# A change to a kernel

A Trainium2 kernel in Tile. Each change is traced through the code before it is run; then its result is given, and at the end why.

## The inputs

From the reference program:

~~~python
D_MODEL = 1024
BATCH = 1
SEQ = 128
DEPTH = 1
DEC_BATCH = 1
DEC_SEQ = 1024
PAST_LEN = 128
GRID_W = 64
POOL_GROUPS = 4
POOL_GROUP_WIDTH = 128
POOL_WIDTH = POOL_GROUPS * POOL_GROUP_WIDTH
POOL_WINDOWS = (2, 4, 8, 16)
LRU_WIDTH = D_MODEL
LRU_HEADS = 16
LRU_HEAD_DIM = LRU_WIDTH // LRU_HEADS
CONV_WIDTH = 4
CONV_LEFT = 2
LRU_C = 8.0
N_EXPERTS = 16
EXPERT_FF = 2048
CAPACITY_FACTOR = 2
N_MOD = 6
IN_WIDTH = POOL_WIDTH + LRU_WIDTH + 2 * D_MODEL
EPS = 1e-6
kernel_name = 'hybrid_pool_rglru_ecmoe_diffusion_step'
_drawn_inputs = setup_inputs
def setup_inputs(seed: int = 0) -> dict:
    key = jax.random.key(seed)
    ks = jax.random.split(key, 32)
    f32 = jnp.float32
    D, P, R, H, Dh, E, F = D_MODEL, POOL_WIDTH, LRU_WIDTH, LRU_HEADS, LRU_HEAD_DIM, N_EXPERTS, EXPERT_FF
    def nrm(k, shape, s):
        return jax.random.normal(k, shape, f32) * s
    a0 = jax.random.uniform(ks[19], (DEPTH, 2, R), f32, 0.9, 0.999)
    return {
        'x_prompt': nrm(ks[0], (BATCH, SEQ, D), 1.0),
        'x_sample': nrm(ks[1], (DEC_BATCH, DEC_SEQ, D), 1.0),
        'state_lru': nrm(ks[2], (DEC_BATCH, DEPTH, 2, R), 0.5),
        'c': nrm(ks[3], (DEC_BATCH, D), 1.0),
        'c_ctx': nrm(ks[4], (D,), 1.0),
        'norm1_g': 1.0 + nrm(ks[5], (DEPTH, D), 0.02),
        'norm2_g': 1.0 + nrm(ks[6], (DEPTH, D), 0.02),
        'final_g': 1.0 + nrm(ks[7], (D,), 0.02),
        'w_mod': nrm(ks[8], (DEPTH, D, N_MOD * D), 0.5 * D ** -0.5),
        'b_mod': nrm(ks[9], (DEPTH, N_MOD * D), 0.02),
        'w_in': nrm(ks[10], (DEPTH, D, IN_WIDTH), D ** -0.5),
        'pool_w': nrm(ks[11], (DEPTH, POOL_GROUPS, POOL_GROUP_WIDTH, POOL_GROUP_WIDTH), POOL_GROUP_WIDTH ** -0.5),
        'pool_scale': 1.0 + nrm(ks[12], (DEPTH, P), 0.02),
        'conv_w': nrm(ks[13], (DEPTH, CONV_WIDTH, R), CONV_WIDTH ** -0.5),
        'conv_b': nrm(ks[14], (DEPTH, R), 0.02),
        'lru_wr': nrm(ks[15], (DEPTH, 2, H, Dh, Dh), Dh ** -0.5),
        'lru_br': nrm(ks[16], (DEPTH, 2, R), 0.02),
        'lru_wi': nrm(ks[17], (DEPTH, 2, H, Dh, Dh), Dh ** -0.5),
        'lru_bi': nrm(ks[18], (DEPTH, 2, R), 0.02),
        'lru_lambda': jnp.log(a0) - jnp.log1p(-a0),
        'w_br_pool': nrm(ks[20], (DEPTH, P, D), P ** -0.5),
        'w_br_lru': nrm(ks[21], (DEPTH, R, D), R ** -0.5),
        'w_out': nrm(ks[22], (DEPTH, D, D), D ** -0.5),
        'router_w': nrm(ks[23], (DEPTH, D, E), D ** -0.5),
        'exp_w1': nrm(ks[24], (DEPTH, E, D, F), D ** -0.5),
        'exp_w3': nrm(ks[25], (DEPTH, E, D, F), D ** -0.5),
        'exp_w2': nrm(ks[26], (DEPTH, E, F, D), F ** -0.5),
    }
def setup_inputs(seed=0):
    import zlib
    import numpy as np
    out = dict(_drawn_inputs(seed))
    spreads = {}
    factors = {'state_lru': 6.698,
     'norm1_g': 3.91,
     'norm2_g': 8.0,
     'final_g': 7.812,
     'pool_scale': 8.0,
     'lru_br': 8.0,
     'lru_bi': 7.358,
     'conv_b': 3.486}
    for name, (base, spread) in spreads.items():
        noise = np.random.default_rng([zlib.crc32(name.encode()), seed]).standard_normal(out[name].shape)
        drawn = base * np.exp(spread * noise) if base else spread * noise
        out[name] = jnp.asarray(drawn.astype(out[name].dtype))
    for name, factor in factors.items():
        out[name] = (out[name] * factor).astype(out[name].dtype)
    return out
~~~

## The kernel

This version passes the check below. Parts that the changes do not touch are left out, as marked.

~~~python
from contextlib import ExitStack
import concourse.bass as bass
import concourse.tile as tile
from concourse import mybir
from concourse._compat import with_exitstack
from concourse.masks import make_identity
F32 = mybir.dt.float32
F32R = mybir.dt.float32r
BF16 = mybir.dt.bfloat16
I32 = mybir.dt.int32
U32 = mybir.dt.uint32
AF = mybir.ActivationFunctionType
OP = mybir.AluOpType
AX = mybir.AxisListType
PSUM = bass.MemoryType.PSUM
DRAM = bass.MemoryType.DRAM
P = 128
D = 1024
# ... lines 19 to 24 stand in the diff
NCH = T // CH
PW = 512
KP = PW // P
E = 16
FF = 2048
KF = FF // P
CAP = 128
PCAP = 16
S = CAP + PCAP
# ... lines 34 to 37 left out
GW = 64
WINDOWS = (2, 4, 8, 16)
@with_exitstack
def hybrid_step_kernel(ctx: ExitStack, tc: tile.TileContext, x_prompt, x_sample, state_lru, c, c_ctx,
# ... lines 42 to 45 left out
    V, A, G, PE, SY = nc.vector, nc.scalar, nc.gpsimd, nc.tensor, nc.sync
    def x_rows(i):
        return x_prompt[0] if i == 0 else x_sample[0, (i - 1) * P:i * P, :]
    const = ctx.enter_context(tc.tile_pool(name="const", bufs=1))
    dram = ctx.enter_context(tc.tile_pool(name="dram", bufs=1, space=DRAM))
    tpp = ctx.enter_context(tc.tile_pool(name="tpp", bufs=2, space=PSUM))
    ctx.enter_context(tc.manual_schedule())
    def tp_tile():
        return tpp.tile([P, 512], F32, name="tp")
# ... lines 55 to 58 left out
    rows_d = dram.tile([8, D], F32, name="rows_d")
    hn_d = dram.tile([SL, D], F32, name="hn_d")
    hp_d = dram.tile([SP, D], F32, name="hp_d")
    x3_d = dram.tile([SL, D], F32, name="x3_d")
# ... lines 63 to 65 left out
    big = p1.enter_context(tc.tile_pool(name="big", bufs=1))
    pst = ExitStack()
# ... lines 68 to 83 stand in the diff
    for nm, ap, n in (("state", state_lru, 16), ("bm", b_mod, 48), ("ps", pool_scale, 4)):
        IB[nm] = ofs
        G.dma_start(par_b[ofs:ofs + n], flat(ap, n))
        ofs += n
    n_b = ofs
    col_a = const.tile([P, P], F32, name="col_a")
    col_b = const.tile([P, P], F32, name="col_b")
# ... lines 91 to 101 left out
    def softplus():
        A.activation(l_a, lamc, AF.Abs)
        A.activation(l_e, l_a, AF.Exp, scale=-1.0)
        V.tensor_scalar(l_z, l_e, 2.0, None, op0=OP.add)
        V.reciprocal(l_z, l_z)
        V.tensor_tensor(l_z, l_e, l_z, op=OP.mult)
        V.tensor_tensor(l_q, l_z, l_z, op=OP.mult)
        V.tensor_scalar(l_a, l_q, 1.0 / 17.0, 1.0 / 15.0, op0=OP.mult, op1=OP.add)
        for n in (13, 11, 9, 7, 5, 3, 1):
            V.tensor_tensor(l_a, l_a, l_q, op=OP.mult)
            V.tensor_scalar(l_a, l_a, 1.0 / n, None, op0=OP.add)
        V.tensor_tensor(l_a, l_a, l_z, op=OP.mult)
        V.tensor_scalar(l_e, lamc, -1.0, 0.0, op0=OP.mult, op1=OP.max)
        V.scalar_tensor_tensor(l_a, l_a, 2.0, l_e, op0=OP.mult, op1=OP.add)
        V.tensor_scalar(pk, l_a, 8.0, None, op0=OP.mult)
        V.tensor_scalar(nk, l_a, -8.0, None, op0=OP.mult)
# ... lines 118 to 121 left out
        def go(s, which=(0, 1)):
# ... lines 123 to 133 left out
    modc = const.tile([P, 3, 2, 16], F32, name="modc")
    s1 = const.tile([P, 2, KD], F32, name="s1")
    modcol = const.tile([P, 8, KD], F32, name="modcol")
    st_c = const.tile([P, 2, KD], F32, name="st_c")
    ss1 = const.tile([P, NT], F32, name="ss1")
    ss2 = const.tile([P, NT], F32, name="ss2")
    ss3 = const.tile([P, NT], F32, name="ss3")
    rs1, go1 = rms(ss1, "a", NT)
# ... lines 142 to 150 stand in the diff
        h, l = hi, lo
        if len(sh) == 2:
            h = hi[:, :sh[0] * sh[1]].rearrange("p (a b) -> p a b", a=sh[0])
            l = lo[:, :sh[0] * sh[1]].rearrange("p (a b) -> p a b", a=sh[0])
        A.copy(h, raw)
        eng.tensor_tensor(l, raw, h.bitcast(F32), op=OP.subtract)
        return h, l
# ... lines 158 to 162 left out
        PE.matmul(out, whi, xhi, start=first, stop=False)
        PE.matmul(out, whi, xlo, start=False, stop=False)
        PE.matmul(out, wlo, xhi, start=False, stop=last)
    hn_hi = big.tile([P, KD, T], F32R, name="hn_hi", tag="H1")
    hn_lo = big.tile([P, KD, T], F32R, name="hn_lo", tag="H2")
    wm = w_mod[0]
    pmod = ExitStack()
    mrp = pmod.enter_context(tc.tile_pool(name="mrp", bufs=1, side="right"))
# ... lines 171 to 174 left out
        tv = t[:, :4 * na].rearrange("p (a r) -> p a r", r=4)
        bm = col_b[:, IB["bm"] + g * 16 + a0:IB["bm"] + g * 16 + a0 + na]
        mtmp = mrp.tile([P, na, 2], F32, name="mtmp", bufs=2)
        V.tensor_tensor(mtmp, tv[:, :, 0:2], bm[:, :, None].to_broadcast([P, na, 2]), op=OP.add)
        V.tensor_tensor(modc[:, g, :, a0:a0 + na].rearrange("p z a -> p a z"), tv[:, :, 2:4], mtmp, op=OP.add)
    seq = []
# ... lines 181 to 184 left out
    for j in range(2, 6):
        seq += [("g1", j), ("bp", j)]
    seq += [("g1", 6), ("g1", 7), ("bp", 6), ("bp", 7)]
# ... lines 188 to 196 stand in the diff
    need = []
    for i, (kind, j) in enumerate(seq):
        if kind == "m":
# ... lines 200 to 208 stand in the diff
            need.append((i, w[:, c0:c0 + P], KP if kind == "bp" else KD, P))
    raws, spl = {}, {}
    issued = [0]
    def issue(n):
# ... lines 213 to 219 stand in the diff
    def do_split(n):
# ... lines 221 to 231 stand in the diff
        hi, lo = w
        cs = slice(ch * CH, (ch + 1) * CH)
# ... lines 234 to 237 left out
    def dense(w, kt, xh, xl):
        a3 = acc_tile()
        for ch in range(NCH):
            dense_chunk(a3, w, kt, xh, xl, ch)
        return a3
    p0 = ExitStack()
    xsp = p0.enter_context(tc.tile_pool(name="xsp", bufs=1))
# ... lines 245 to 287 stand in the diff
                kk = 4 * h + k
# ... lines 289 to 383 stand in the diff
    p0.close()
    pst.close()
    psg = ExitStack()
    sgp = psg.enter_context(tc.tile_pool(name="sgp", bufs=2))
# ... lines 388 to 394 stand in the diff
    graw = lp.tile([P, 4, P], F32, name="graw")
    G.memset(graw, 0.0)
# ... lines 397 to 408 left out
        V.tensor_scalar(vc, vpad[:, 2:2 + LT], ca("cw", 16 + j), ca("cb", j), op0=OP.mult, op1=OP.add)
        for k, o in ((0, 0), (1, 1), (3, 3)):
            V.scalar_tensor_tensor(vc, vpad[:, o:o + LT], ca("cw", 8 * k + j), vc, op0=OP.mult, op1=OP.add)
# ... lines 412 to 414 left out
        G.tensor_tensor(vlo, vc, vhi.bitcast(F32), op=OP.subtract)
# ... lines 416 to 418 left out
        V.tensor_tensor(glo, graw, ghi.bitcast(F32), op=OP.subtract)
# ... lines 420 to 476 left out
    PADL = 16 * 80
    PADT = PADL + 144
    pool_sb = {}
    def pool_setup():
        dp = pdp.enter_context(tc.tile_pool(name="dp", bufs=1, reuse_waits="tile"))
# ... lines 482 to 484 left out
        pp = pool_sb["pool"] = ppk.enter_context(tc.tile_pool(name="pp", bufs=1, reuse_waits="tile"))
# ... lines 486 to 492 left out
        pool_sb["icp"] = icp = pp.tile([P, 4, P], F32, name="icp")
# ... lines 494 to 503 left out
        pool_sb["pwh"] = pp.tile([P, 4, P], F32R, name="pwh")
        pool_sb["pwl"] = pp.tile([P, 4, P], F32R, name="pwl")
    def pool_evac(g, a3):
        pp, ppad = pool_sb["pool"], pool_sb["pad"]
        lat = ppad[:, :PADL].rearrange("p (r c) -> p r c", c=80)[:, :, 8:8 + GW]
        pro = ppad[:, PADL + 8:PADL + 8 + SP]
        A.copy(pro, a3[:, 0, :SP])
# ... lines 511 to 516 stand in the diff
            nx = bufs[n % 2]
            l, r = (1, 0) if n == 0 else (1 << (n - 1), 1 << (n - 1))
            V.tensor_tensor(nx[:, a + l:b - r], cur[:, a:b - r - l], cur[:, a + l + r:b], op=OP.add)
            cur, a, b = nx, a + l, b - r
        pl = bufs[(g + 1) % 2][:, :T]
        cl = cur[:, :PADL].rearrange("p (r c) -> p r c", c=80)[:, :, 8:8 + GW]
        cp = cur[:, PADL + 8:PADL + 8 + SP]
        pll = pl[:, SP:].rearrange("p (r c) -> p r c", c=GW)
# ... lines 525 to 532 stand in the diff
            V.tensor_tensor(pwl, pwr, pwh.bitcast(F32), op=OP.subtract)
        ph = pp.tile([P, T], F32R, name="ph", tag="ph")
        plo = pp.tile([P, T], F32R, name="plo")
        V.tensor_copy(ph, pl)
        V.tensor_tensor(plo, pl, ph.bitcast(F32), op=OP.subtract)
        pool_sb[g] = (pl, ph, plo)
    def pool_mm(g):
        pl, ph, plo = pool_sb[g]
        a3 = acc_tile()
        for ch in range(NCH):
            cs = slice(ch * CH, (ch + 1) * CH)
            mm3(a3[:, ch, :CH], pool_sb["pwh"][:, g, :], pool_sb["pwl"][:, g, :], ph[:, cs], plo[:, cs], True, True)
        A.activation(pl.rearrange("p (a b) -> p a b", a=3), a3[:, :, :CH], AF.Copy, scale=cb("ps", g))
        V.tensor_copy(pool_sb["yh"][:, g, :], pl)
        G.tensor_tensor(pool_sb["yl"][:, g, :], pl, pool_sb["yh"][:, g, :].bitcast(F32), op=OP.subtract)
    mod_ps = {}
    def mod_block(q, h, w):
        t = mod_ps.setdefault(q, tp_tile() if h == 0 else None)
        hi, lo = w
        for k in range(4):
            kk = 4 * h + k
            PE.matmul(t[:, :256], cond[:, kk, :], hi[:, k, :], start=kk == 0, stop=False)
            PE.matmul(t[:, :256], cond[:, kk, :], lo[:, k, :], start=False, stop=kk == KD - 1)
        if h:
            mrow = mrp.tile([4, 256], F32, name="mrow", bufs=2)
# ... lines 558 to 576 stand in the diff
        sto = mrp.tile([64, P], F32, name="mr", bufs=1)[:16]
        A.copy(sto, t[:16, :P])
        SY.dma_start(new_state.rearrange("a b z (j q) -> (a b z j) q", q=P), sto)
# ... lines 580 to 584 left out
    late = []
# ... lines 586 to 591 left out
        a3 = dense(spl.pop(("g2", j)), KD, hn_hi, hn_lo)
# ... lines 593 to 602 left out
    for i in range(HEAD + 2, len(seq)):
# ... lines 604 to 610 left out
        if kind == "bl" and j == 0:
            mg_hi = pool_sb["dp"].tile([P, KD, T], F32R, name="mg_hi", tag="D")
# ... lines 613 to 619 stand in the diff
        if kind == "bp":
            a3 = dense(w, KP, pool_sb["yh"], pool_sb["yl"])
        elif kind == "bl":
            a3 = acc_tile()
            hi, lo = w
            parts = [(y_hi, (hi, lo)), (y_lo, (hi,))]
            for n, (y, ws) in enumerate(parts[::-1] if j == KD - 1 else parts):
                for ch in range(NCH):
                    cs = slice(ch * CH, (ch + 1) * CH)
# ... lines 629 to 632 left out
        else:
            a3 = dense(w, KD, hn_hi, hn_lo)
        for f in late:
            f()
        late = []
        if kind == "v":
            v_evac(a3)
            gates(j - 1)
            conv(j)
            do_split(i + 5)
# ... lines 643 to 649 stand in the diff
                scans(KD - 2)
                gates(KD - 1)
                do_split(i + 5)
                gates_rest(KD - 1)
            if j == 3:
                ppk.close()
                yhp = pyh.enter_context(tc.tile_pool(name="yhp", bufs=1, reuse_waits="tile"))
# ... lines 657 to 694 left out
    def row(r):
        return bass.AP(tensor=rows_d.tensor, offset=rows_d.offset + r * D, ap=[[0, P], [1, D]])
    pyh.close()
    wop = pyh.enter_context(tc.tile_pool(name="wop", bufs=1, reuse_waits="tile"))
# ... lines 699 to 733 left out
    acc2 = pw.enter_context(tc.tile_pool(name="acc2", bufs=6, space=PSUM, reuse_waits="tile"))
    g1r, mrows = [wo_g[:, KD * D:(KD + 1) * D].bitcast(F32), wop.tile([P, D], F32, name="g1r1")], {}
    for z in range(2):
        G.dma_start(g1r[z], row(z))
    x2s = {}
    for i in (1, 2):
        x2s[i] = sgp.tile([P, T], F32, name="sg")[:, :D]
# ... lines 741 to 745 left out
    route = ctx.enter_context(tc.tile_pool(name="route", bufs=1, side="right"))
    x2p = route.tile([P, D], F32, name="x2p")
    lg = route.tile([P, NT, E], F32, name="lg")
# ... lines 749 to 752 left out
    lgi = route.tile([P, E], I32, name="lgi")
# ... lines 754 to 766 left out
    rk = prk.enter_context(tc.tile_pool(name="rk", bufs=1, side="right", reuse_waits="tile"))
    ptk = ExitStack()
    tk = ptk.enter_context(tc.tile_pool(name="tk", bufs=2, side="right", reuse_waits="tile"))
# ... lines 770 to 789 left out
        mrows[z] = [tk.tile([P, D], F32, name=f"s2r{z}", bufs=1),
                    tk.tile([P, D], F32, name="t2r", bufs=1) if z else rk.tile([P, D], F32, name="t2r0", tag="arow")]
# ... lines 792 to 797 left out
        x2s[8] = tk.tile([P, D], F32, name="x2l", tag="s2r0", bufs=1)
# ... lines 799 to 802 left out
        hs = slice(h * 512, (h + 1) * 512)
# ... lines 804 to 809 left out
        ks = range(KD)
# ... lines 811 to 828 left out
        PE.matmul(out, xhi, whi, start=first, stop=False)
        PE.matmul(out, xlo, whi, start=False, stop=False)
        PE.matmul(out, xhi, wlo, start=False, stop=last)
    hns, hts, lts = {}, {}, {}
    def norm2_a(i):
        hns[i] = tk.tile([P, D], F32, name="hn", bufs=2)
        A.activation(hns[i], x2s[i], AF.Square, accum_out=ss2[:, i:i + 1])
# ... lines 836 to 870 left out
        V.tensor_reduce(m, l, axis=AX.X, op=OP.max)
# ... lines 872 to 875 left out
        V.tensor_reduce(m, l, axis=AX.X, op=OP.add)
# ... lines 877 to 880 left out
    wins = rk.tile([P, 8, 7], F32, name="wins")
    rank = rk.tile([P, 8], F32, name="rank")
    upto = route.tile([P, P], BF16, name="upto")
    ones = route.tile([P, P], BF16, name="ones")
# ... lines 885 to 887 left out
    def constants():
        G.iota(iof, pattern=[[1, P]], base=1, channel_multiplier=0, allow_small_or_imprecise_dtypes=True)
        G.iota(iop, pattern=[[0, 1]], base=1, channel_multiplier=1, allow_small_or_imprecise_dtypes=True)
# ... lines 891 to 897 stand in the diff
            for j in range(8):
                G.memset(bits[:, n, j:j + 1], j << (27 - 3 * n))
        G.memset(th, 0.0)
        G.memset(met, 1.0)
        V.tensor_scalar(tri, iof, iop, None, op0=OP.is_lt)
        V.tensor_scalar(upto, iof, iop, None, op0=OP.is_ge)
# ... lines 904 to 909 left out
    arow = None
    def first_row(a, b):
        nonlocal arow
        if a == 0:
            arow = rk.tile([P, SL], F32, name="arow")
        t = tp_tile()
        for i in range(a, b):
# ... lines 917 to 937 stand in the diff
        G.tensor_copy(p[:, :, :, 0], l)
        G.tensor_tensor(r, l, p[:, :, :, 0], op=OP.subtract)
# ... lines 940 to 955 left out
    def list_make(pool, e, hot):
        t = tp_tile()
        for i in range(8):
# ... lines 959 to 967 stand in the diff
        V.tensor_tensor(lgv[:, e:e + 1], c[:, 0:1], c[:, 6:7], op=OP.add)
    pval = route.tile([E, PCAP], F32, name="pval")
    pidx = route.tile([E, PCAP], U32, name="pidx")
# ... lines 971 to 973 left out
    pa_ = rk.tile([E, P], F32, name="pa")
# ... lines 975 to 1000 left out
        V.tensor_scalar(pgf, pgf, 1.0, None, op0=OP.add)
    def part_ranks(i0, i1, a, b, c):
        for i in range(i0, i1):
            first_rank(i, a, b, c)
# ... lines 1005 to 1042 left out
    ew = pe.enter_context(tc.tile_pool(name="ew", bufs=1, reuse_waits="tile"))
    chunks = []
    for e in range(E):
        for fb in range(4):
# ... lines 1047 to 1052 left out
    NC = len(chunks)
    RB, HB, AH, GQ, GH = 5, 6, 4, 1, 1
    M0 = 3
# ... lines 1056 to 1065 stand in the diff
            hl[n] = (ew.tile([P, 8, 256], F32R, name="hi", bufs=HB), ew.tile([P, 8, 256], BF16, name="lo", bufs=HB))
            A.copy(hl[n][0], raw[n])
    def split_lo(n, m=6):
        if 0 <= n < NC:
            hi, lo = hl[n]
            r = raw.pop(n)
# ... lines 1072 to 1080 stand in the diff
            split_hi(nxt[0])
            nxt[0] += 1
            while nxt[1] < nxt[0] - lag:
                split_lo(nxt[1], m)
                nxt[1] += 1
    def x_fetch(src, idx, tag="xg"):
        xg = ew.tile([P, D], F32, name="xg", tag=tag, bufs=2 if tag == "rows" else 1)
        G.indirect_dma_start(out=xg, out_offset=None, in_=src,
                             in_offset=bass.IndirectOffsetOnAxis(ap=idx, axis=0))
        return xg
# ... lines 1091 to 1125 stand in the diff
    def search():
        for n in range(10):
            V.tensor_tensor(cand, bits[:, n, :, None].to_broadcast([P, 8, E]),
# ... lines 1129 to 1141 left out
        V.tensor_tensor(gt, l8, tb, op=OP.is_gt)
        V.tensor_tensor(eq, l8, tb, op=OP.is_equal)
# ... lines 1144 to 1155 left out
        V.scalar_tensor_tensor(stb, stb, float(CAP), stb, op0=OP.is_le, op1=OP.mult)
        V.tensor_tensor(slo, sta, stb, op=OP.add)
        yield
    g2r = ep.tile([P, D], F32, name="g2r")
# ... lines 1160 to 1165 left out
    xps = {}
    def prompt_cols(g, pg):
        xps[g] = ep.tile([P, KD, P], F32, name="xp", tag="xp")
# ... lines 1169 to 1175 left out
    def x_parts(xf, eng=G):
        x2 = ep.tile([P, KD, 2 * S], F32R, name="x2")
        xb = ep.tile([P, KD, S], BF16, name="xb")
# ... lines 1179 to 1182 left out
    def first_x(xg):
        x2 = ep.tile([P, KD, 2 * S], F32R, name="x2")
        xb = ep.tile([P, KD, S], BF16, name="xb")
# ... lines 1186 to 1200 stand in the diff
    def products(ws, x2, xb, first, last, step=None):
        for a, w, k0 in ws:
# ... lines 1203 to 1218 left out
        return acc3.tile([P, 2, 512], F32, name="ac")
# ... lines 1220 to 1227 left out
        G.indirect_dma_start(out=x3_d[:, :], out_offset=bass.IndirectOffsetOnAxis(ap=lgi[:, e:e + 1], axis=0),
                             in_=rows, in_offset=None, compute_op=OP.add)
    sq4 = ep.tile([P, 8, 3], F32, name="sq4")
    last = {}
# ... lines 1232 to 1239 left out
        cs = slice(d0 * P, d1 * P)
# ... lines 1241 to 1253 left out
        cs = slice(d0 * P, d1 * P)
# ... lines 1255 to 1269 left out
        G.indirect_dma_start(out=x3_d.rearrange("r (h d) -> (r h) d", h=2),
                             out_offset=bass.IndirectOffsetOnAxis(ap=lgi2, axis=0),
                             in_=rows, in_offset=None, compute_op=OP.add)
# ... lines 1273 to 1287 left out
    def finish_prompt(g):
# ... lines 1289 to 1302 left out
        for h in range(2):
            hs = slice(h * 512, (h + 1) * 512)
            t = tp_tile()
            PE.matmul(t, oh, pr[:, hs], start=True, stop=True)
# ... lines 1307 to 1314 stand in the diff
    for e in range(E):
        x2, xb = X.pop(e)
# ... lines 1317 to 1319 left out
        for fb in range(4):
            hs = []
            for w in range(2):
                h = ep.tile([P, 4, S], F32, name=f"h{w}")
                for q in range(0, 2, GQ):
# ... lines 1325 to 1328 left out
                    for i in range(GQ):
                        sums(aa[i], h[:, 2 * (q + i):2 * (q + i) + 2])
                        base += 1
                        if (e, fb, w, q + i) == (0, 3, 1, 0):
                            for _ in find:
                                pass
                            hot = list_hot(ep, V, 1, slo[:, :, 1])
                        if (fb, w, q + i) != (3, 1, 1):
                            ahead(base + AH, M0 if e == 0 else 6)
# ... lines 1338 to 1343 stand in the diff
                if prev is not None and fb == 0 and w == 0:
                    finish(*prev)
                    prev = None
# ... lines 1347 to 1353 stand in the diff
                if e == 7 and (fb, w) == (3, 1):
                    prompt_cols(1, pgr)
# ... lines 1356 to 1367 left out
        ot = ep.tile([P, KD, S], F32, name="ot")
        if e % 8 == 0:
            yps[e // 8] = ep.tile([P, KD, P], F32, name="yps")
# ... lines 1371 to 1415 left out
        o = ew.tile([P, 8, 256], F32R, name="hi", bufs=HB).rearrange("p a b -> p (a b)")[:, :D].bitcast(F32)
# ... lines 1417 to 1447 left out
    junk = ew.tile([P, 8, 256], F32R, name="hi", bufs=HB).rearrange("p a b -> p (a b)")[:, :D].bitcast(F32)
    A.activation(junk, x2p, AF.Square, accum_out=ss3[:, 0:1])
# ... lines 1450 to 1457 left out
def kernel(**inputs):
# ... lines 1459 to 1465 left out
    for name in _INS:
        a = _np.ascontiguousarray(inputs[name])
        arrays[f"in_{name}_dram"] = a
        args.append(nc.dram_tensor(f"in_{name}_dram", a.shape, _mybir.dt.from_np(a.dtype), kind="ExternalInput").ap())
    for i, (shape, dtype) in enumerate(_OUTS):
        dt = _mybir.dt.from_np(_np.dtype(dtype))
        args.append(nc.dram_tensor(f"out_{i}_dram", shape, dt, kind="ExternalOutput").ap())
# ... lines 1473 to 1476 left out
~~~

## The check

Each version is built for the chip and then run in the instruction-level simulator with its race detector on. The run must end, and the outputs must be finite and agree with the reference within bounds. A version can fail by a data race, a semaphore race, a deadlock, NaN or inf, wrong values, a read of memory that it has not written, or a refusal by the build. The simulator fills memory that was never written with NaN and refuses most reads of bytes that still belong to an earlier tile. Tile gives a tile its slot at its first write; tiles of one tag take their slots in the order in which the code first writes them, while other ready work may be reordered; a deadlock over slots is found when the kernel is built.

## Change 1, to the kernel above

~~~diff
--- before.py
+++ after.py
@@ -19,6 +19,12 @@
 KD = D // P
 SP = 128
 SL = 1024
+NGT = 2
+G0, G1, GX, G2 = 3, 8, 9, 15
+FL, FM = 0, 0
+AG = (0, 6, 8, 10, 12, 14)
+DP = (1, 3, 5, 7)
+GM = range(12, 22)
 T = SP + SL
 NT = T // P
 CH = 384
@@ -68,16 +74,17 @@
     ini = pst.enter_context(tc.tile_pool(name="ini", bufs=1))
     ident = const.tile([P, P], F32, name="ident")
     make_identity(nc, ident)
+    zer = ini.tile([P, P], F32, name="zer")
+    V.memset(zer, 0.0)
     par_a = ini.tile([P, P], F32, name="par_a")
     par_b = ini.tile([P, P], F32, name="par_b")
     def flat(ap, n):
         return bass.AP(tensor=ap.tensor, offset=ap.offset, ap=[[P, n], [1, P]])
     IA, ofs = {}, 0
-    for nm, ap, n in (("c", c, 8), ("ctx", c_ctx, 8), ("n1", norm1_g, 8), ("n2", norm2_g, 8),
-                                     ("cw", conv_w, 32), ("cb", conv_b, 8), ("br", lru_br, 16),
-                                     ("bi", lru_bi, 16), ("lam", lru_lambda, 16)):
+    for nm, ap, n in (("n1", norm1_g, 8), ("n2", norm2_g, 8), ("cw", conv_w, 32), ("cb", conv_b, 8),
+                      ("br", lru_br, 16), ("bi", lru_bi, 16), ("lam", lru_lambda, 16)):
         IA[nm] = ofs
-        (A if nm in ("c", "ctx", "n1", "n2") else G).dma_start(par_a[ofs:ofs + n], flat(ap, n))
+        (A if nm in ("n1", "n2", "cb") else G).dma_start(par_a[ofs:ofs + n], flat(ap, n))
         ofs += n
     n_a = ofs
     IB, ofs = {}, 0
@@ -142,9 +149,11 @@
     rs2, go2 = rms(ss2, "b", NT)
     rs3, go3 = rms(ss3, "c", NT)
     pa = ExitStack()
-    acc = pa.enter_context(tc.tile_pool(name="acc", bufs=2, space=PSUM))
+    acc = pa.enter_context(tc.tile_pool(name="acc", bufs=1, space=PSUM))
+    turn = [0]
     def acc_tile():
-        return acc.tile([P, 3, 512], F32, name="a3")
+        turn[0] += 1
+        return acc.tile([P, 3, 512], F32, name="a3", tag=f"a3{(turn[0] + 1) % 2}")
     def split(raw, to=None, eng=V):
         hi, lo = to if to else [wp.tile([P, 1024], F32R, name=n) for n in ("hi", "lo")]
         sh = list(raw.shape[1:])
@@ -188,9 +197,9 @@
     full = [("v", 0), ("v", 1), ("g2", 0), ("g2", 1)]
     for n, jb in enumerate(seq[4:]):
         full.append(jb)
-        if n < 32:
+        if n < 32 - 2 * NGT:
             full.append(("m", n))
-    head = [("a", n) for n in range(8)] + [("v", 0), ("v", 1)] + [("a", n) for n in range(8, 16)]
+    head = [("a", n) for n in range(4)] + [("v", 0), ("v", 1)] + [("a", n) for n in range(4, 16)]
     seq = head + full[2:] + [("bl", j) for j in range(8)]
     HEAD, AR = len(head), 6
     first = {"v": 512, "p": 0, "g1": 1536, "g2": 2560, "bp": 0, "bl": 0}
@@ -200,9 +209,9 @@
             q, h = divmod(j, 2)
             need.append((i, wm[h * 512:(h + 1) * 512, 2048 + q * 256:2048 + (q + 1) * 256], 4, 256))
         elif kind == "a":
-            g, k = divmod(j, 8)
-            need.append((i, wm[k * P:(k + 1) * P, :2 * D].rearrange("p (z f) -> p z f", z=2)
-                         [:, :, g * 512:(g + 1) * 512], 2, 512))
+            g, h = divmod(j, 4)
+            need.append((i, wm[2 * h * P:2 * (h + 1) * P, :2 * D].rearrange("(k p) (z f) -> p k z f", p=P, z=2)
+                         [:, :, :, g * 256:(g + 1) * 256], 2, 512))
         else:
             w = w_br_pool[0] if kind == "bp" else w_br_lru[0] if kind == "bl" else w_in[0]
             c0 = first[kind] + j * P
@@ -213,7 +222,11 @@
         while issued[0] < min(n, len(need)):
             i, w, kt, nc_ = need[issued[0]]
             v = raw_tile(i)[:, :kt * nc_].rearrange("p (k f) -> p k f", k=kt)
-            SY.dma_start(v, w if seq[i][0] == "a" else w.rearrange("(k p) f -> p k f", p=P))
+            if seq[i][0] == "a":
+                for k in range(2):
+                    SY.dma_start(v[:, k].rearrange("p (z f) -> p z f", z=2), w[:, k])
+            else:
+                SY.dma_start(v, w.rearrange("(k p) f -> p k f", p=P))
             raws[i] = v
             issued[0] += 1
     done_split = [0]
@@ -221,11 +234,11 @@
         while done_split[0] < min(n, len(seq)):
             i = done_split[0]
             issue(i + 1)
-            if i < 8 and i % 2:
+            if seq[i][0] == "a" and seq[i][1] in DP:
                 spl[seq[i]] = raws.pop(i)
             else:
-                spl[seq[i]] = split(raws.pop(i), vsp[seq[i][1]] if seq[i] in head[8:10] else None,
-                                    G if seq[i][0] == "a" and i % 2 else V)
+                spl[seq[i]] = split(raws.pop(i), vsp[seq[i][1]] if seq[i] in head[4:6] else None,
+                                    G if (seq[i][0] == "a" and seq[i][1] in AG) or seq[i] == ("v", 1) or (seq[i][0] == "m" and seq[i][1] in GM) else V)
             done_split[0] += 1
             issue(i + (AR if i + AR < HEAD else 3))
     def dense_chunk(a3, w, kt, xh, xl, ch, hook=None):
@@ -245,43 +258,34 @@
     xs = xsp.tile([P, NT + 3, D], F32, name="xs")
     junk = xsp.tile([P, D], F32, name="junk")
     vsp = [[xsp.tile([P, 1024], F32R, name=f"v{n}{j}") for n in ("h", "l")] for j in range(2)]
+    SY.dma_start(junk[:KD, :P], flat(c_ctx, KD))
+    SY.dma_start(junk[KD:2 * KD, :P], flat(c, KD))
     for i in range(NT):
         SY.dma_start(xs[:, i + 3, :], x_rows(i))
     issue(AR)
-    def sq1(g):
-        for i in range(3 * g, 3 * g + 3):
+    def sq1(a, b):
+        for i in range(a, b):
             A.activation(junk, xs[:, i + 3, :], AF.Square, accum_out=ss1[:, i:i + 1])
     def norm1(g):
         for i in range(3 * g, 3 * g + 3):
             V.tensor_scalar(xs[:, i + 3, :], xs[:, i + 3, :], rs1[:, i:i + 1], None, op0=OP.mult)
-    zer = ini.tile([P, P], F32, name="zer")
-    G.memset(zer, 0.0)
     cond = mrp.tile([P, KD, P], F32R, name="cond")
     for k in range(KD):
         V.tensor_copy(cond[:, k, :], zer)
-    sq1(0)
-    sq1(1)
-    go1(slice(0, 6))
-    norm1(0)
-    norm1(1)
-    tpa = tp_tile()
-    PE.transpose(tpa[:, :n_a], par_a[:n_a], ident[:n_a, :n_a])
-    A.copy(col_a[:, :n_a], tpa[:, :n_a])
-    tpb = tp_tile()
-    PE.transpose(tpb[:, :n_b], par_b[:n_b], ident[:n_b, :n_b])
-    V.tensor_copy(col_b[:, :n_b], tpb[:, :n_b])
     sil = mrp.tile([P, 2, KD], F32, name="sil")
-    A.activation(sil[:, 0, :], col_a[:, IA["ctx"]:IA["ctx"] + KD], AF.Silu)
-    A.activation(sil[:, 1, :], col_a[:, IA["c"]:IA["c"] + KD], AF.Silu)
-    sil4 = mrp.tile([P, KD, 4], F32, name="sil4")
-    G.memset(sil4, 0.0)
+    sil4 = const.tile([P, KD, 4], F32, name="sil4")
+    V.memset(sil4, 0.0)
+    tpc = tp_tile()
+    PE.transpose(tpc[:, :2 * KD], junk[:2 * KD, :P], ident[:2 * KD, :2 * KD])
+    A.activation(sil, tpc[:, :2 * KD].rearrange("p (z k) -> p z k", z=2), AF.Silu)
+    A.activation(sil4[:, 0, :1], zer[:, :1], AF.Sqrt)
     for z in range(2):
         V.tensor_copy(cond[:, :, z], sil[:, z, :])
         V.tensor_copy(sil4[:, :, z], sil[:, z, :])
     for z in range(2):
         V.tensor_tensor(cond[:, :, 2 + z], sil[:, z, :], cond[:, :, z].bitcast(F32), op=OP.subtract)
     xv = xs[:, :NT].rearrange("p i d -> p (i d)").rearrange("p (g k t) -> p k g t", g=3, k=KD)
-    def x_cols1(g, h):
+    def x_cols1(g, h, eng):
         t = acc_tile()
         for i in range(3):
             for k in range(4):
@@ -289,95 +293,154 @@
                 PE.transpose(t[:, i, k * P:(k + 1) * P], xs[:, 3 * g + 3 + i, kk * P:(kk + 1) * P], ident)
         o = xv[:, 4 * h:4 * h + 4, g].rearrange("p k (i t) -> p i k t", i=3)
         v = t.rearrange("p i (k t) -> p i k t", k=4)
-        if h:
+        if eng is A:
             A.copy(o, v)
         else:
             V.tensor_copy(o, v)
+    def params():
+        tpa = tp_tile()
+        PE.transpose(tpa[:, :n_a], par_a[:n_a], ident[:n_a, :n_a])
+        V.tensor_copy(col_a[:, :n_a], tpa[:, :n_a])
+        tpb = tp_tile()
+        PE.transpose(tpb[:, :n_b], par_b[:n_b], ident[:n_b, :n_b])
+        V.tensor_copy(col_b[:, :n_b], tpb[:, :n_b])
     def hn_cols(k):
         for x, z in ((xv[:, k, 0, :SP], 0), (xv[:, k, 0, SP:], 1), (xv[:, k, 1:], 1)):
             V.tensor_scalar(x, x, s1[:, z, k:k + 1], modc[:, 0, z, k:k + 1], op0=OP.mult, op1=OP.add)
         A.copy(hn_hi[:, k, :].rearrange("p (g t) -> p g t", g=3), xv[:, k])
+    def hn_first(k):
+        for g in range(3):
+            for x, z in (((xv[:, k, 0, :SP], 0), (xv[:, k, 0, SP:], 1)), ((xv[:, k, 1:], 1),), ())[g]:
+                V.tensor_scalar(x, x, s1[:, z, k:k + 1], modc[:, 0, z, k:k + 1], op0=OP.mult, op1=OP.add)
+            A.copy(hn_hi[:, k, g * CH:(g + 1) * CH], xv[:, k, g])
+        for g in range(3):
+            cs = slice(g * CH, (g + 1) * CH)
+            V.tensor_tensor(hn_lo[:, k, cs], xv[:, k, g], hn_hi[:, k, cs].bitcast(F32), op=OP.subtract)
     def hn_low(k):
-        (G if k % 4 == 3 else V).tensor_tensor(
+        (G if k == 3 else V).tensor_tensor(
             hn_lo[:, k, :].rearrange("p (g t) -> p g t", g=3), xv[:, k],
             hn_hi[:, k, :].bitcast(F32).rearrange("p (g t) -> p g t", g=3), op=OP.subtract)
     mps = {}
-    def mod_first(g, k):
-        if k == 0:
-            mps[g] = [tp_tile(), tp_tile()]
-        w = spl.pop(("a", 8 * g + k))
-        if g == 0 and k % 2:
-            for z in range(2):
-                PE.matmul(mps[g][z][:4], sil4[:, k, :], w[:, z, :], start=False, stop=k == KD - 1)
-            return
-        hi, lo = w
-        for w in (hi, lo):
-            for z in range(2):
-                PE.matmul(mps[g][z][:4], cond[:, k, :4], w[:, z, :], start=w is hi and k == 0, stop=w is lo and k == KD - 1)
-    def mod_second(g):
-        mrow = xsp.tile([P, D], F32, name="mrow1", tag="junk")[:4].rearrange("p (z f) -> p z f", z=2)
-        A.copy(mrow[:, 0, :], mps[g][0][:4])
-        V.tensor_copy(mrow[:, 1, :], mps[g][1][:4])
+    sum4 = mrp.tile([4, 2], F32, name="sum4")
+    V.tensor_tensor(sum4, ident[:4, :2], ident[:4, 2:4], op=OP.add)
+    def mod_first(n):
+        q, h = divmod(n, 4)
+        t = mps.setdefault(q, None)
+        if t is None:
+            t = mps[q] = tp_tile()
+        w = spl.pop(("a", n))
+        fresh = n % 4 == (1 if q == 0 else 0)
+        last = n % 4 == (0 if n == 99 else 3)
+        for i in range(2):
+            k = 2 * h + i
+            if n in DP:
+                PE.matmul(t[:4], sil4[:, k, :], w[:, i, :], start=fresh and i == 0, stop=last and i == 1)
+            else:
+                for a in range(2):
+                    PE.matmul(t[:4], cond[:, k, :4], w[a][:, i, :], start=fresh and i == a == 0, stop=last and i == a == 1)
+    mrow1 = {}
+    def mod_low(q):
+        mrow1[q] = xsp.tile([P, D], F32, name="mrow1", tag="junk")[:4, :512]
+        A.copy(mrow1[q][:, :256], mps[q][:4, :256])
+        (A.copy if q else V.tensor_copy)(mrow1[q][:, 256:], mps[q][:4, 256:])
+    def mod_second(q):
         t = tp_tile()
-        for a in range(8):
-            PE.transpose(t[:, 4 * a:4 * a + 4], mrow[:, a // 4, (a % 4) * P:(a % 4 + 1) * P], ident[:4, :4])
-        tv = t[:, :32].rearrange("p (b a r) -> p b a r", b=2, r=4)
-        for b in range(2):
-            bm = col_b[:, IB["bm"] + 8 * b + 4 * g:IB["bm"] + 8 * b + 4 * g + 4]
-            mtmp = mrp.tile([P, 4, 2], F32, name="mtmp1", bufs=2)
-            V.tensor_tensor(mtmp, tv[:, b, :, 0:2], bm[:, :, None].to_broadcast([P, 4, 2]), op=OP.add)
-            V.tensor_tensor(modc[:, 0, :, 8 * b + 4 * g:8 * b + 4 * g + 4].rearrange("p z a -> p a z"),
-                            tv[:, b, :, 2:4], mtmp, op=OP.add)
-        for z in range(2):
-            V.scalar_tensor_tensor(s1[:, z, 4 * g:4 * g + 4], modc[:, 0, z, 8 + 4 * g:12 + 4 * g], 1.0,
-                                   col_a[:, IA["n1"] + 4 * g:IA["n1"] + 4 * g + 4], op0=OP.add, op1=OP.mult)
+        for a in range(4):
+            PE.matmul(t[:, 2 * a:2 * a + 2], mrow1[q][:, a * P:(a + 1) * P], sum4, start=True, stop=True)
+        k = slice(2 * q, 2 * q + 2)
+        bm = col_b[:, IB["bm"]:IB["bm"] + 16].rearrange("p (b a) -> p b a", b=2)[:, :, k, None]
+        m = modc[:, 0].rearrange("p z (b a) -> p b a z", b=2)
+        V.tensor_tensor(m[:, :, k], t[:, :8].rearrange("p (b a z) -> p b a z", b=2, z=2),
+                        bm.to_broadcast([P, 2, 2, 2]), op=OP.add)
+        V.scalar_tensor_tensor(s1[:, :, k].rearrange("p z a -> p a z"), m[:, 1, k], 1.0,
+                               col_a[:, IA["n1"] + 2 * q:IA["n1"] + 2 * q + 2, None].to_broadcast([P, 2, 2]),
+                               op0=OP.add, op1=OP.mult)
     def dense_v(j, k):
         hi, lo = spl["v", j]
         for ch in range(NCH):
             cs = slice(ch * CH, (ch + 1) * CH)
             mm3(va[j][:, ch, :CH], hi[:, k, :], lo[:, k, :], hn_hi[:, k, cs], hn_lo[:, k, cs], k == 0, k == KD - 1)
-    sq1(2)
+    sq1(0, 3)
+    go1(slice(0, 3))
+    norm1(0)
+    sq1(3, 6)
+    go1(slice(3, 6))
+    norm1(1)
+    x_cols1(0, 0, A)
+    sq1(6, 7)
+    x_cols1(0, 1, V)
+    sq1(7, 9)
     go1(slice(6, 9))
-    x_cols1(0, 0)
-    x_cols1(0, 1)
+    do_split(1)
+    params()
+    norm1(2)
+    x_cols1(1, 0, A)
+    x_cols1(1, 1, A)
     do_split(2)
-    norm1(2)
-    x_cols1(1, 0)
-    x_cols1(1, 1)
+    mod_first(1)
+    mod_first(0)
+    do_split(3)
+    x_cols1(2, 0, V)
+    x_cols1(2, 1, A)
     do_split(4)
-    mod_first(0, 0)
-    mod_first(0, 1)
-    x_cols1(2, 0)
-    x_cols1(2, 1)
-    for k in range(2, KD):
-        do_split(min(2 * k + 1, 9))
-        mod_first(0, k)
+    mod_first(2)
+    mod_first(3)
+    do_split(6)
+    mod_low(0)
+    do_split(7)
     mod_second(0)
+    mod_first(4)
+    do_split(9)
+    mod_first(5)
+    turn[0] += FL
     va = [acc_tile(), acc_tile()]
-    hn_cols(0)
+    hn_first(0)
+    for j in range(2):
+        dense_v(j, 0)
     hn_cols(1)
-    hn_low(0)
     do_split(10)
-    done = 0
-    for k in range(KD):
-        if k == 3:
-            mod_second(1)
-            hn_cols(4)
-        elif k != 2 and k + 2 < KD:
-            hn_cols(k + 2)
-        if k == 3:
-            hn_cols(5)
-        if k + 1 < KD:
-            hn_low(k + 1)
-        m = (2, 5, 8)[min(k, 2)]
-        do_split(10 + m)
-        for j in range(2):
-            dense_v(j, k)
-        while done < m:
-            mod_first(1, done)
-            done += 1
-        if k == 5:
-            softplus()
+    hn_low(1)
+    mod_first(6)
+    mod_first(7)
+    for q in range(4):
+        k = 2 * q
+        m = 4 * q + 8
+        if q:
+            for n in {1: (8, 9), 2: (12, 13, 14, 15), 3: ()}[q]:
+                mod_first(n)
+            if q == 2:
+                mod_low(3)
+            if q == 2:
+                hn_low(5)
+            dense_v(0, k)
+            if q == 2:
+                mod_second(3)
+            dense_v(1, k)
+            if q == 2:
+                hn_first(6)
+                hn_cols(7)
+                hn_low(7)
+            if q == 1:
+                do_split(12)
+                hn_low(k + 1)
+                mod_first(10)
+                mod_first(11)
+        if q == 0:
+            do_split(14)
+            mod_low(1)
+        elif q == 1:
+            do_split(18)
+            mod_low(2)
+        else:
+            do_split(HEAD + 2)
+        dense_v(0, k + 1)
+        if q < 2:
+            mod_second(q + 1)
+        dense_v(1, k + 1)
+        if q < 2:
+            hn_first(k + 2)
+            hn_cols(k + 3)
+    softplus()
     do_split(HEAD + 2)
     spl.pop(("v", 0))
     spl.pop(("v", 1))
@@ -388,7 +451,7 @@
     lw = ExitStack()
     lqp = lw.enter_context(tc.tile_pool(name="lqp", bufs=1))
     lt = lw.enter_context(tc.tile_pool(name="lt", bufs=1))
-    lp = lw.enter_context(tc.tile_pool(name="lp", bufs=1))
+    lp = lw.enter_context(tc.tile_pool(name="lp", bufs=1, reuse_waits="tile"))
     vpad = lp.tile([P, LW], F32, name="vpad")
     for a, b in ((0, 2), (LL, LL + 2), (1156, LW)):
         G.memset(vpad[:, a:b], 0.0)
@@ -511,6 +574,8 @@
         A.copy(lat[:, 0:4], a3[:, 0, SP:CH].rearrange("p (r c) -> p r c", c=GW))
         for q in range(2):
             A.copy(lat[:, 4 + 6 * q:10 + 6 * q], a3[:, 1 + q, :CH].rearrange("p (r c) -> p r c", c=GW))
+        if g:
+            pool_mm(g - 1)
         cur, a, b = ppad, 0, PADT
         bufs = [pp.tile([P, PADT], F32, name=f"pw{i}") for i in range(2)]
         for n in range(g + 1):
@@ -525,8 +590,8 @@
         icb = pool_sb["icl"][:, g, None, :].to_broadcast([P, 16, GW])
         V.tensor_tensor(pll, cl, icb, op=OP.mult)
         V.tensor_tensor(pll, pll, lat, op=OP.subtract)
-        V.tensor_tensor(pl[:, :SP], cp, pool_sb["icp"][:, g, :], op=OP.mult)
-        V.tensor_tensor(pl[:, :SP], pl[:, :SP], pro, op=OP.subtract)
+        G.tensor_tensor(pl[:, :SP], cp, pool_sb["icp"][:, g, :], op=OP.mult)
+        G.tensor_tensor(pl[:, :SP], pl[:, :SP], pro, op=OP.subtract)
         if g == 0:
             pwr, pwh, pwl = (pool_sb[n] for n in ("pwr", "pwh", "pwl"))
             V.tensor_copy(pwh, pwr)
@@ -558,19 +623,24 @@
             A.copy(mrow, t[:4, :256])
             later.append([5, lambda: mod_cols(1 + q // 8, 2 * (q % 8), 2, mrow)])
     def mod_rows():
+        V.memset(modcol[:, 6:], 0.0)
         for z in range(2):
             V.tensor_copy(modcol[:, z, :], modc[:, 1, z, :8])
             V.scalar_tensor_tensor(modcol[:, 2 + z, :], modc[:, 2, z, :8], 1.0, col_a[:, IA["n2"]:IA["n2"] + KD],
                                    op0=OP.add, op1=OP.mult)
             V.tensor_copy(modcol[:, 4 + z, :], modc[:, 1, z, 8:])
-            V.tensor_copy(modcol[:, 6 + z, :], modc[:, 2, z, 8:])
+            if NGT < 4:
+                V.tensor_copy(modcol[:, 6 + z, :8 - 2 * NGT], modc[:, 2, z, 8:16 - 2 * NGT])
         later.append([2, mod_rows_out])
     def mod_rows_out():
         t = tp_tile()
         PE.transpose(t[:64, :P], modcol.rearrange("p a b -> p (a b)"), ident)
         mr = mrp.tile([64, P], F32, name="mr", bufs=1)
         A.copy(mr, t[:64, :P])
-        SY.dma_start(rows_d.rearrange("r (j q) -> (r j) q", q=P), mr)
+        SY.dma_start(rows_d[:6].rearrange("r (j q) -> (r j) q", q=P), mr[:48])
+        for z in range(2):
+            if NGT < 4:
+                SY.dma_start(rows_d[6 + z].rearrange("(j q) -> j q", q=P)[:8 - 2 * NGT], mr[48 + 8 * z:56 + 8 * z - 2 * NGT])
     def states():
         t = tp_tile()
         PE.transpose(t[:16, :P], st_c.rearrange("p a b -> p (a b)"), ident)
@@ -613,7 +683,7 @@
             mg_lo = big.tile([P, KD, T], F32R, name="mg_lo", tag="H2")
         if kind == "m":
             mod_block(j // 2, j % 2, spl.pop((kind, j)))
-            if j == 31:
+            if j == 31 - 2 * NGT:
                 later.append([5, mod_rows])
             continue
         w = spl.pop((kind, j))
@@ -643,7 +713,8 @@
             gates_rest(j - 1)
         elif kind == "p":
             pool_evac(j, a3)
-            late.append(lambda j=j: pool_mm(j))
+            if j == KP - 1:
+                late.append(lambda: pool_mm(KP - 1))
         elif kind == "g1":
             g1s[j] = gate_evac(a3)
             if j == 0:
@@ -891,7 +962,8 @@
         G.memset(ones, 1.0)
         G.memset(one16, 1.0)
         G.memset(wins, 0.0)
-        G.memset(wins[:, :, 6:7], 1.0)
+        G.memset(wins[:, :7, 6:7], 1.0 + P)
+        G.memset(wins[:, 7:, 6:7], 1.0)
         G.memset(ready, 1.0)
         G.iota(tile1, pattern=[[P, 8]], base=-1, channel_multiplier=0, allow_small_or_imprecise_dtypes=True)
         for n in range(10):
@@ -917,21 +989,24 @@
             PE.matmul(t[:, (i - a) * P:(i - a + 1) * P], first_tiles[0][:, i - a, :], ident, start=True, stop=True)
         A.copy(arow[:, a * P:b * P], t[:, :(b - a) * P])
     def last_rank():
-        beat = rk.tile([P, 7, P], BF16, name="beat")
-        V.tensor_tensor(beat, arow[:, None, 7 * P:].to_broadcast([P, 7, P]), lg[:, 1:8, 0:1].to_broadcast([P, 7, P]),
-                        op=OP.is_gt)
-        V.tensor_reduce(wins[:, :7, 5], beat, axis=AX.X, op=OP.add)
-    def first_rank(i, a, b, c):
+        beat = first_rank(7, 0, 8, 1)
+        t = tp_tile()
+        for i in range(7):
+            PE.matmul(t[:, i:i + 1], beat[:, i * P:(i + 1) * P], ones[:, 0:1], start=True, stop=True)
+        V.tensor_reduce(rank, wins, axis=AX.X, op=OP.add)
+        V.tensor_tensor(rank[:, :7], rank[:, :7], t[:, :7], op=OP.subtract)
+    def first_rank(i, a, b, c, which=(0, 1, 2)):
         m = lg[:, 1 + i, 0:1]
         beat = rk.tile([P, SL], BF16, name="beat")
-        for x, y, op, n in ((a, min(b, i), OP.is_ge, 0), (max(a, i), b, OP.is_gt, c)):
-            if x < y:
+        for w, x, y, op, n in ((0, a, min(b, i), OP.is_ge, 0), (1, max(a, i), b, OP.is_gt, c)):
+            if x < y and w in which:
                 xy = slice(x * P, y * P)
                 V.tensor_scalar(beat[:, xy], arow[:, xy], m, 0.0, op0=op, op1=OP.add, accum_out=wins[:, i, n:n + 1])
-        if a <= i < b:
+        if a <= i < b and 2 in which:
             s = slice(i * P, (i + 1) * P)
             V.scalar_tensor_tensor(beat[:, s], arow[:, s], m, tri, op0=OP.is_equal, op1=OP.mult,
                                    accum_out=wins[:, i, 3:4])
+        return beat
     vres = rk.tile([P, 8, E], F32, name="vr")
     def value_parts(a, b):
         l, r, p = lg[:, 1 + a:1 + b, :], vres[:, a:b], parts[:, a:b]
@@ -959,9 +1034,9 @@
             PE.matmul(t[:, :5], hot[:, i, :], parts[:, i, e, :], start=i == 0, stop=i == 7)
         c = pool.tile([P, 8], F32, name="lc", bufs=1)
         V.tensor_copy(c[:, :5], t[:, :5])
-        V.scalar_tensor_tensor(c[:, 5:6], c[:, 4:5], float(P), c[:, 3:4], op0=OP.mult, op1=OP.add)
-        V.tensor_copy(lgi[:, e:e + 1], c[:, 5:6])
+        V.scalar_tensor_tensor(lgi[:, e:e + 1], c[:, 4:5], float(P), c[:, 3:4], op0=OP.mult, op1=OP.add)
         if e == E - 1:
+            V.scalar_tensor_tensor(c[:, 5:6], c[:, 4:5], float(P), c[:, 3:4], op0=OP.mult, op1=OP.add)
             V.tensor_scalar(lgi2, c[:, 5:6], 2.0, None, op0=OP.mult)
             V.tensor_scalar(tile1, tile1, c[:, 5:6], -1.0, op0=OP.subtract, op1=OP.mult)
         V.tensor_tensor(c[:, 6:7], c[:, 1:2], c[:, 2:3], op=OP.add)
@@ -1056,10 +1131,10 @@
     LM, XC, XP = 0, 4, 5
     SKIP = ((0, 0, 0), (1, 0, 0), (2, 0, 0))
     raw, hl, x3s = {}, {}, {}
-    def load_chunk(n):
+    def load_chunk(n, eng=SY):
         if n < NC:
             r = ew.tile([P, 8, 256], F32, name="raw", bufs=RB)
-            SY.dma_start(r, chunks[n].rearrange("(k p) f -> p k f", p=P))
+            eng.dma_start(r, chunks[n].rearrange("(k p) f -> p k f", p=P))
             raw[n] = r
     def split_hi(n):
         if n < NC:
@@ -1072,9 +1147,24 @@
             if m:
                 V.tensor_tensor(lo[:, :m], r[:, :m], hi[:, :m].bitcast(F32), op=OP.subtract)
             G.tensor_tensor(lo[:, m:], r[:, m:], hi[:, m:].bitcast(F32), op=OP.subtract)
-            load_chunk(n + RB)
-    for n in range(RB):
-        load_chunk(n)
+            if n >= 2:
+                load_chunk(n + RB)
+    acc3 = pe.enter_context(tc.tile_pool(name="acc3", bufs=3, space=PSUM, reuse_waits="tile"))
+    gate2 = []
+    load_chunk(0)
+    for j in range(4 - NGT, 4):
+        if j == 5 - NGT:
+            SY.dma_start(x3_d[7 * P:, :], x2s[8])
+        gate2.append(ew.tile([P, 8, 256], F32R, name="hi", bufs=HB).bitcast(F32))
+        SY.dma_start(gate2[-1], wm[:, 5 * D + j * 256:5 * D + (j + 1) * 256].rearrange("(k p) f -> p k f", p=P))
+    gp = acc3.tile([P, 2, 512], F32, name="ac")
+    gdone = [0]
+    def gate2_to(n):
+        for i in range(gdone[0], n):
+            j, k = divmod(i + (4 - NGT) * KD, KD)
+            PE.matmul(gp[:4, j // 2, (j % 2) * 256:(j % 2 + 1) * 256], sil4[:, k, :], gate2[j - 4 + NGT][:, k, :],
+                      start=k == 0, stop=k == KD - 1)
+        gdone[0] = n
     nxt = [0, 0]
     def ahead(n, m=6, lag=1):
         while nxt[0] < min(n, NC + 1):
@@ -1091,35 +1181,39 @@
     norm2_a(8)
     router_a(8)
     router_b(8)
+    gate2_to(G0)
     G.tensor_tensor(hns[8], x2s[8], mrows[1][0], op=OP.mult)
     part_ranks(0, 4, 6, 7, 4)
     go2(slice(8, 9), (0,))
     A.activation(ready[:, 0:1], ready[:, 1:2], AF.Exp)
+    first_rank(6, 0, 7, 1, (0,))
     go2(slice(8, 9), (1,))
-    part_ranks(4, 6, 6, 7, 4)
-    part_ranks(6, 7, 0, 7, 1)
     router_c(8)
+    A.activation(hns[8][:, :512], hns[8][:, :512], AF.Copy, scale=rs2[:, 8:9])
     affinities_a(8, 9)
     pg = x_fetch(hp_d[:, :], pgi[:, 0:1], "rows")
-    A.activation(hns[8], hns[8], AF.Copy, scale=rs2[:, 8:9])
+    A.activation(hns[8][:, 512:], hns[8][:, 512:], AF.Copy, scale=rs2[:, 8:9])
     affinities_b(8, 9)
     first_cols(7, 8)
+    part_ranks(4, 6, 6, 7, 4)
+    first_rank(6, 0, 7, 1, (1, 2))
     first_row(7, 8)
-    G.tensor_tensor(hns[8], hns[8], mrows[1][1], op=OP.add)
+    gate2_to(G1)
+    for h in range(2):
+        hs = slice(h * 512, (h + 1) * 512)
+        G.tensor_tensor(hns[8][:, hs], hns[8][:, hs], mrows[1][1][:, hs], op=OP.add)
     SY.dma_start(hn_d[7 * P:, :], hns[8])
+    load_chunk(1)
     value_parts(6, 8)
     last_rank()
-    part_ranks(7, 8, 0, 8, 1)
-    V.tensor_reduce(rank, wins, axis=AX.X, op=OP.add)
+    gate2_to(GX)
     hot = list_hot(rk, V, 0, rank)
     list_make(rk, 0, hot)
     xg = x_fetch(hn_d[:, :], lgi[:, 0:1])
-    SY.dma_start(x3_d[7 * P:, :], x2s[8])
     ahead(1, 6, 0)
     ptk.close()
     prk.close()
     ep = pe.enter_context(tc.tile_pool(name="ep", bufs=1, reuse_waits="tile"))
-    acc3 = pe.enter_context(tc.tile_pool(name="acc3", bufs=3, space=PSUM))
     l8 = lg[:, 1:, :]
     cand = ep.tile([P, 8, E], I32, name="cand")
     msk = ep.tile([P, 7, 8, E], BF16, name="msk")
@@ -1186,15 +1280,22 @@
         def parts_of(x, ks, a, b, eng):
             A.copy(x2[:, ks, a:b], x)
             eng.tensor_tensor(x2[:, ks, S + a:S + b], x, x2[:, ks, a:b].bitcast(F32), op=OP.subtract)
-            A.copy(xb[:, ks, a:b], x)
-        parts_of(xps[0][:, :, :PCAP], slice(0, KD), CAP, S, G)
+            return lambda: A.copy(xb[:, ks, a:b], x)
+        parts_of(xps[0][:, :, :PCAP], slice(0, KD), CAP, S, G)()
+        for n in range(2, RB + 2):
+            load_chunk(n, A if n <= RB else SY)
         next(find)
-        ahead(2, 6, 0)
+        ahead(2, 6, 1)
+        low = []
         for h in range(2):
             t = tp_tile()
             for k in range(4):
                 PE.transpose(t[:, k * P:(k + 1) * P], xg[:, (4 * h + k) * P:(4 * h + k + 1) * P], ident)
-            parts_of(t.rearrange("p (a b) -> p a b", a=4), slice(4 * h, 4 * h + 4), 0, CAP, V)
+            if h:
+                gate2_to(NGT * KD)
+            low.append(parts_of(t.rearrange("p (a b) -> p a b", a=4), slice(4 * h, 4 * h + 4), 0, CAP, V))
+        for f in low:
+            f()
         ahead(4, 6, 0)
         return x2, xb
     yps = {}
@@ -1307,8 +1408,14 @@
             V.tensor_tensor(x2p[:, hs], x2p[:, hs], t, op=OP.add)
     find = search()
     prompt_cols(0, pg)
+    brow = ep.tile([P, KD, P], F32, name="yps")[:2].rearrange("p a b -> p (a b)")
+    A.dma_start(brow, bass.AP(tensor=b_mod.tensor, offset=b_mod.offset + 5 * D, ap=[[0, 2], [1, D]]))
+    gate2_to(G2)
     X = {0: first_x(xg)}
-    A.dma_start(g2r, row(7))
+    grow = ep.tile([P, KD, S], F32, name="ot")[:2].rearrange("p a b -> p (a b)")[:, :D]
+    gs = slice((4 - NGT) * 256, D)
+    V.tensor_tensor(grow[:, gs], gp[:2].rearrange("p a b -> p (a b)")[:, gs], brow[:, gs], op=OP.add)
+    SY.dma_start(rows_d[6:, gs], grow[:, gs])
     fetched = {}
     base = 0
     prev = None
@@ -1338,6 +1445,8 @@
                 hs.append(h)
                 if w == 0:
                     A.activation(h, h, AF.Silu)
+                if (e, fb, w) == (0, 0, 1):
+                    A.dma_start(g2r, row(7))
                 if fb == 1 and w == 0 and 0 < e < E - 1:
                     list_make(ep, e + 1, hot)
                     fetched = x_fetch(hn_d[:, :], lgi[:, e + 1:e + 2])
@@ -1347,7 +1456,7 @@
                     if e == 8:
                         fp = finish_prompt(0)
                         next(fp)
-                if e == 8 and (fb, w) in ((1, 0), (1, 1)):
+                if e == 8 and (fb, w) in ((2, 0), (2, 1)):
                     next(fp, None)
                 if e == 7 and (fb, w) == (2, 0):
                     pgr = x_fetch(hp_d[:, :], pgi[:, 1:2], "rows")
~~~

### Trace

Step 1, hunks in diff order.
- Constants: NGT=2 and split/matmul index sets.
- `zer` moves to V; `c`, `c_ctx` leave `par_a`.
- `acc` becomes bufs=1 with tags a30/a31.
- `full` drops four "m" entries; `head` is reordered.
- "a" weights become [P,2,512] blocks, two DMAs each.
- `do_split`: new raw and engine choices.
- Norm-1 prologue, `mod_first`, `mod_low`, `mod_second` and the `dense_v` loop are rewritten.
- `lp` gains `reuse_waits`.
- `pool_mm(g-1)` moves into `pool_evac`; two V operations move to G.
- `mod_rows` writes half of rows 6 and 7.
- `wins` base, `last_rank`, `first_rank` change; `lgi` is written directly.
- `load_chunk` takes an engine; `acc3` opens earlier; `gate2` and `gp` are new.
- `first_x` loads chunks 2..6 and defers `xb`; `brow` and `grow` are new; the `g2r` load moves; `finish_prompt` steps move.

Step 2, head positions. `head` is a0..a3 at 0..3, v0 and v1 at 4 and 5, a4..a15 at 6..17, so HEAD=18. `do_split(2)` precedes `mod_first(1)` and `mod_first(0)`; `do_split(4)` precedes 2 and 3; `do_split(9)` covers a4..a6 before 5; `do_split(10)` covers a7; `do_split(14)` covers a8..a11; `do_split(18)` covers a12..a15 before q=2 uses them. `head[4:6]` names v0 and v1. Every `spl.pop` finds its entry.

Step 3, can the split tiles run out of slots? `do_split(14)` leaves four pairs unread. The depth of `wp` is left out. In the unchanged steady loop, `do_split(i + 5)` after entry i has been consumed also leaves i+1..i+4 unread, so four is already exercised. Raw a5 (position 7) is held while index 13 is issued; at most the SY queue waits for `mod_first(5)`, which needs nothing from that DMA.

Step 4, accumulation in `mod_first`. For q=0 the order is 1, 0, 2, 3, and `fresh` is true at n=1, so the start flag comes on the first matmul of the bank; stop is at n=3, i=1. For q=1..3 the order is ascending, with start at n=4, 8, 12. Would a misplaced start erase a partial sum? One start per bank per q is issued, first, so the Trainium skill's PSUM rule on one `first_mm` per group is met.

Step 5, modulation layout. Block columns are z*256+f. `mod_second` takes a=0..3 as (b, a), and `sum4[r,z]` is 1 at r=z and r=z+2, adding the hi and lo rows. `t[:, :8]` read as (b a z) matches. Biases use `col_b` [P,2,2,1], and s1 uses `m[:, 1, k]`, the scale half at 8+k. Q covers k=2q, 2q+1; `hn_first(2)` follows `mod_second(1)`, `hn_first(4)` follows `mod_second(2)`, `hn_first(6)` follows `mod_second(3)`. Low parts: 1 before the loop, 3 in q=1, 5 at the head of q=2, 7 in q=2; the even ones in `hn_first`. All precede their `dense_v`.

Step 6, PSUM. `tpp` has two banks and `acc` two tiles of three: eight. The tp sequence is mps0, t, mps1, t, mps2, t, mps3, t; `mod_low(q)` empties each before a third is needed. Six `x_cols1` calls alternate a30/a31, then `va` takes one each. `junk` receives the c rows, then Square output, then the `mrow1` tiles; each mrow1 is read by its `mod_second` before the next `mod_low` in program order.

Step 7, `x_cols1` in place. Group g writes slots 3g..3g+2 and reads 3g+3..3g+5; group 1 overwrites group 0's sources only after both of its calls. Distances hold for g=2 as well (writes 6..8, reads 9..11, normed by `norm1(2)` beforehand).

Step 8, pool. For g=1, `pool_mm(0)` runs before the new pw, ph and plo tiles are first written, and after `a3` has been copied out. Its own `acc_tile` takes the other tag. The moved G operations read `cp`, `icp`, `pro`, all SBUF. The last group is still run from `late`.

Step 9, gate columns. m indices now end at 27; j==27 queues `mod_rows` after its own `mod_cols`, q 12 and 13 filling modc 8..11 of g=2. Modcol rows 6 and 7 are zeroed and four columns each written. Rows_d 6 and 7 receive columns 0..511 there; `grow[:, 512:1024]` supplies the rest from wm columns 5*D+512 on plus `b_mod`. Does anything read row 7 earlier? `A.dma_start(g2r, row(7))` now comes at (0,0,1), after the SY write of `rows_d[6:, gs]`. Reads of row 6 stand in lines left out; `finish_prompt` runs from e=8.

Step 10, `gp`. i=0..7 is j=2, i=8..15 is j=3, both in half 1 of the tile. J=3's start clears bits of a bank whose j=2 group has finished; data stays. `gate2_to` reaches 3, 8, 9, 15, 16. The reader `grow` follows 16. `sil4` now lives in `const`, so it survives `mrp`. `acc3` opens earlier, but no close stands between the old and new places, so the six banks were already free.

Step 11, hi and raw rings. `hi`: two gate tiles, then hi0..hi3 by `ahead(4,6,0)`: exactly HB=6; hi4 comes after gate2 is read. `raw`: chunks 0..4 fill RB=5; chunk 5, on A, needs chunk 0, split by `ahead(1,6,0)` earlier. Chunk 6 on SY is issued before `split_lo(1)`, which frees its slot. Is this a cycle? `split_hi(1)` runs on A and `split_lo(1)` on V and G, needing chunk 1, loaded before on SY, and `xg` from G; nothing there waits on a later SY entry. SY alone waits. `split_lo` loads only from n=2, so chunk 7 follows 6 with no repeat.

Step 12, ranks. `first_rank(7, 0, 8, 1)` sets beat[p, x]=1 where token x is at least tile-7 token p. Summing over p and taking 128 minus it counts strict wins by tile 7, as the old `is_gt` did; the base 1+P supplies 128. Slices 0..6 of `beat` are not altered by the tie step on slice 7. Tile 6's three parts run as (0,) then (1,2), complete. Counts to 128 in BF16 ones and zeros sum exactly in fp32.

Step 13, `first_x`. The two tp tiles are both held until the `low` copies; no other tp tile is written between. `brow` (tag yps) and `grow` (tag ot) are released before `yps[0]` and the first `ot`. `x2s[8]` goes to `x3_d` earlier; `norm2_a(8)` follows immediately, so its data was already complete.

Step 14, weighing. No fault was followed to the end. The riskiest new access is chunk 6's early claim on chunk 1's raw slot, closed by `ahead(4, 6, 0)` freeing it without SY; next is the late write of rows 6 and 7, closed by the moved `A.dma_start(g2r, row(7))`. Unseen lines (depth of `wp`, readers of row 6) leave some risk. The version is expected to pass.

Verdict before the run: it passes the check (chance of passing: 77 in 100).

### Result

The version passed the check.

## Why change 1 passed

A near version read memory that it had not written, or went out of bounds:

~~~text
RuntimeError: Attempt to read data for sbuf tensor hn_lo_129 (id: 35) accessed memory that's uninitialized
~~~

From that version to this one:

~~~diff
--- before.py
+++ after.py
@@ -411,6 +411,6 @@
             if q == 2:
                 mod_low(3)
-            if q > 1:
-                pass
+            if q == 2:
+                hn_low(5)
             dense_v(0, k)
             if q == 2:
~~~

The prologue fills `hn_lo` one k slice at a time, from scattered places. `hn_first(k)` writes both parts for k = 0, 2, 4 and 6. `hn_cols(k)` writes only `hn_hi` for k = 1, 3, 5 and 7, so each odd slice needs its own `hn_low`: `hn_low(1)` before the loop, `hn_low(k + 1)` under `q == 1` for 3, `hn_low(7)` under `q == 2`, and for 5 only

`if q == 2:` / `hn_low(5)`

`dense_v(j, k)` passes `hn_lo[:, k, cs]` to `mm3`. In trip q = 2, k is 4, so `dense_v(0, k + 1)` reads slice 5. `hn_low(5)` stands before `dense_v(0, k)` in that trip, after `hn_cols(5)` at the end of trip q = 1, so the slice is written in time.

The near version has `if q > 1: pass` there, and no other printed line writes slice 5 of `hn_lo` before that read. Its message names `hn_lo_129` and uninitialized memory, which fits. The reading instruction is not named; likely it is the first `mm3` of `dense_v(0, 5)`.

The deciding rule, that every byte a matmul reads must first be written, comes from the message and the stated check. What a chip would read there was not run.

The trace in hindsight. The forecast was right. Step 5 decided it: it places the low parts 1, 3, 5 and 7 and says "All precede their dense_v", which recounts correctly. Step 14 ranked other accesses as riskier and did not single out slice 5.

Step 10 is false in "no close stands between the old and new places": `ptk.close()` and `prk.close()` both stand there. The pools printed in them, `tk` and `rk`, name no PSUM space, so these closes give no visible bank; that the six banks were free rests on left-out lines.

Step 3 rested on the unseen depth of `wp`, and step 9 on unseen readers of row 6. The pass settles both for this build in the simulator, and the slot order of chunk 6 in step 11.

To carry over. When a prologue that writes a buffer slice by slice is re-ordered into special-cased loop trips, list the writer of each slice of each half (here `hn_hi` and `hn_lo`, k = 0 to 7) and place it before the first matmul that reads that slice.
